# A change to a kernel

A Trainium2 kernel in Tile. Each change is traced through the code before it is run; then its result is given, and at the end why.

## The inputs

From the reference program:

~~~python
D_MODEL = 1024
BATCH = 1
SEQ = 256
DEPTH = 2
N_MIXERS = 2
N_NSA_LAYERS = (DEPTH + 1) // 2
N_DIFF_LAYERS = DEPTH // 2
HEAD_DIM = 64
ROPE_DIM = HEAD_DIM // 4
ROPE_THETA = 500000.0
NSA_HEADS = D_MODEL // HEAD_DIM
NSA_GROUPS = 4
NSA_HPG = NSA_HEADS // NSA_GROUPS
CMP_BLOCK = 32
CMP_STRIDE = 16
CMP_HIDDEN = 2 * HEAD_DIM
SEL_BLOCK = 64
SEL_TOPK = 16
WINDOW = 512
NSA_Q_CHUNK = 64
NSA_Q_W = NSA_HEADS * HEAD_DIM
NSA_KV_W = NSA_GROUPS * HEAD_DIM
NSA_IN = NSA_Q_W + 6 * NSA_KV_W + 3 * NSA_HEADS
DIFF_HEADS = D_MODEL // (2 * HEAD_DIM)
DIFF_V_DIM = 2 * HEAD_DIM
DIFF_W = DIFF_HEADS * 2 * HEAD_DIM
DIFF_IN = 3 * DIFF_W
ATT_BLOCK = 128
D_FF = 4 * D_MODEL
EPS = 1e-6
NEG_INF = -1e30
SEL_FORCE = 1e6
kernel_name = "hybrid_nsa_diffattn_adaln_trunk"
~~~

The reference program's inputs, by name, type and shape:

~~~text
x: float32 [1, 256, 1024]
c: float32 [1, 1024]
positions: int32 [1, 256]
ln_mix_g: float32 [2, 1024]
ln_mlp_g: float32 [2, 1024]
w_ada: float32 [2, 1024, 6144]
b_ada: float32 [2, 6144]
w_mlp_in: float32 [2, 1024, 4096]
w_mlp_out: float32 [2, 4096, 1024]
nsa_w_in: float32 [1, 1024, 2608]
nsa_b_gate: float32 [1, 48]
nsa_q_gain: float32 [1, 64]
nsa_k_gain: float32 [1, 3, 64]
nsa_pe_k: float32 [1, 32, 64]
nsa_w_ck1: float32 [1, 2048, 128]
nsa_w_ck2: float32 [1, 128, 64]
nsa_pe_v: float32 [1, 32, 64]
nsa_w_cv1: float32 [1, 2048, 128]
nsa_w_cv2: float32 [1, 128, 64]
nsa_w_out: float32 [1, 1024, 1024]
diff_w_in: float32 [1, 1024, 3072]
diff_q_gain: float32 [1, 64]
diff_k_gain: float32 [1, 64]
diff_lq1: float32 [1, 64]
diff_lk1: float32 [1, 64]
diff_lq2: float32 [1, 64]
diff_lk2: float32 [1, 64]
diff_subln_g: float32 [1, 128]
diff_w_out: float32 [1, 1024, 1024]
~~~

## The kernel

This version passes the check below. Parts that the changes do not touch are left out, as marked.

~~~python
import math
from contextlib import ExitStack
import concourse.bass as bass
import concourse.tile as tile
from concourse import mybir
from concourse._compat import with_exitstack
F32 = mybir.dt.float32
F32R = mybir.dt.float32r
BF16 = mybir.dt.bfloat16
I32 = mybir.dt.int32
AF = mybir.ActivationFunctionType
ALU = mybir.AluOpType
AX = mybir.AxisListType
PSUM = bass.MemoryType.PSUM
P = 128
D = 1024
KT = D // P
S = 256
DFF = 4096
EPS = 1e-6
# ... lines 21 to 27 left out
def body(ctx: ExitStack, tc: tile.TileContext, a):
    nc = tc.nc
    vec, act, pool, pe = nc.vector, nc.scalar, nc.gpsimd, nc.tensor
    cp = ctx.enter_context(tc.tile_pool(name="cp", bufs=1))
    wp = ctx.enter_context(tc.tile_pool(name="wp", bufs=1))
    tp = ctx.enter_context(tc.tile_pool(name="tp", bufs=1))
    ap_ = ctx.enter_context(tc.tile_pool(name="ap", bufs=1))
# ... lines 35 to 46 stand in the diff
        return w4("z4", F32R).rearrange("p (i s) -> p i s", i=4)
    def small(shape, name, bufs=3, dt=F32):
        return sp.tile(shape, dt, name=name, tag=name, bufs=bufs)
    def split(h, l, src):
        act.copy(h, src)
        vec.tensor_tensor(l, src, h.bitcast(F32), op=ALU.subtract)
    def mm3(out, x, w, start, stop):
        pe.matmul(out, x[0], w[0], start=start, stop=False, skip_group_check=True)
        pe.matmul(out, x[0], w[1], start=False, stop=False, skip_group_check=True)
        pe.matmul(out, x[1], w[0], start=False, stop=stop, skip_group_check=True)
# ... lines 57 to 62 stand in the diff
            f = next(g, None)
            if f is not None:
                yield f
    def chain(*gens):
        for g in gens:
            yield from g
# ... lines 69 to 109 left out
    def run_late(hold):
        while late:
            ada_pe(*late.pop(0), hold, "sc")
    def ada_pe(rs, n, fin, hold, tag="tr"):
        m = n // P
        ps = bank(tag)
        for k in range(KT):
            c = k % 4
            w = rs[k * m // KT].rearrange("p (k n) -> p k n", n=n)[:, k % (KT // m)]
            pe.matmul(ps[32 * c : 32 * c + 32, 0:n], condz[:, k], w, start=k < 4, stop=k >= 4,
                      skip_group_check=True, tile_position=(0, 32 * c))
        acc = tmp()[:, 0:n]
        act.copy(acc, ps[:, 0:n])
        if hold is None:
# ... lines 124 to 129 stand in the diff
            pend.pop(0)()
    def do_unit(u, hold=None):
        kind, i = units[u][0:2]
        if kind == "w":
            flush()
        issue(i + ahead_dma[0])
        r = raws.pop(i)
        if kind == "w":
            n = units[u][2]
            pos["split"] += 1
            hi, lo = halves[0][pos["split"] % len(halves[0])]
            h, l = (w4(x, F32R)[:, 0:n] for x in ("wh", "wl"))
# ... lines 142 to 151 left out
        elif kind == "p":
            n = units[u][3]
            rs = [r] + [raws.pop(i + j) for j in range(1, n // P)]
# ... lines 155 to 158 left out
        else:
            _, _, st, k, fin, with_pool = units[u]
            with tc.high_priority(-50):
# ... lines 162 to 165 left out
                    vec.tensor_scalar(st["acc"], r, c, None, op0=ALU.mult)
                elif with_pool:
                    vec.tensor_scalar(r, r, c, None, op0=ALU.mult)
                    pool.tensor_tensor(st["acc"], st["acc"], r, op=ALU.add)
                else:
                    vec.scalar_tensor_tensor(st["acc"], r, c, st["acc"], op0=ALU.mult, op1=ALU.add)
            if k == KT - 1:
                fin(st["acc"])
    def done_to(u, hold=None):
        while pos["unit"] <= u:
            pos["unit"] += 1
            do_unit(pos["unit"] - 1, hold)
    def use(u, only=False):
        ahead = look[0] if only else 0
        for v in range(u, len(units)):
            if units[v][0] == "w":
# ... lines 182 to 187 stand in the diff
        h, l = done.pop(u)
        return lambda c, w: (h[:, c : c + w], l[:, c : c + w])
    def weave(side, fill):
        for n in side:
            for _ in range(n or 0):
                next(fill, None)
        for _ in fill:
            pass
    first = cp.tile([P, P + 8], F32, name="first")
    ident, invf = first[:, 0:P], first[:, P : P + 8]
    consts = cp.tile([P, 256 + 34 + 8], F32, name="consts")
    stage = [small([P, 512], "qn", 2) for _ in range(2)]
# ... lines 200 to 222 left out
    nhalf = cp.tile([P, 1], F32, name="nhalf")
# ... lines 224 to 231 left out
    def rsqrt_mean(ss, w, shape, name, bufs=3):
        m, r, t = (small(shape, name + c, bufs) for c in "mrt")
        vec.tensor_scalar(m, ss, 1.0 / w, EPS, op0=ALU.mult, op1=ALU.add)
        act.activation(t, m, AF.Ln)
        act.activation(r, t, AF.Exp, scale=-0.5)
        vec.tensor_tensor(t, r, r, op=ALU.mult)
        vec.tensor_tensor(t, t, m, op=ALU.mult)
        vec.tensor_scalar(t, t, -0.5, 1.5, op0=ALU.mult, op1=ALU.add)
        vec.tensor_tensor(r, r, t, op=ALU.mult)
        return r
    warm = bank("sc")
    def keep_warm(n):
        for _ in range(n):
# ... lines 245 to 252 left out
    act.activation(cex, ccol, AF.Exp, scale=-1.0)
    act.preload_act_table_set("trig_and_small")
    vec.tensor_scalar(cex, cex, 1.0, None, op0=ALU.add)
    vec.reciprocal(cex, cex)
    cond = cp.tile([P, 8], F32, name="cond")
    vec.tensor_tensor(cond, ccol, cex, op=ALU.mult)
# ... lines 259 to 269 left out
    gates_row = {}
    def ada_cols_pe(acc, bk=None):
# ... lines 272 to 280 left out
        bk = bank()
# ... lines 282 to 299 left out
    def set_scale(l, m, k0, cs):
        n = cs.shape[1]
        b0 = 48 * l + 24 * m + 8 + k0
        c0 = 96 + 16 * m + 8 * l + k0
# ... lines 304 to 310 left out
    def gate_bias(l, m):
        g = cp.tile([P, D], F32, name="g", tag="g", bufs=1)
        c0 = (2 + 3 * m) * D
# ... lines 314 to 316 left out
        bk = bank()
        pe.matmul(bk, onesP, acc, start=True, stop=True)
        ns = slice(n * 512, (n + 1) * 512)
        vec.tensor_tensor(g[:, ns], bk, g[:, ns], op=ALU.add)
    def fin_gate(l, m):
        def f(acc):
            c0 = (2 + 3 * m) * D
            b = small([P, 256], "gb", 1)
            pool.memset(b, 0.0)
            nc.gpsimd.dma_start(b.rearrange("(c r) n -> c r n", c=4)[:, 0], a["b_ada"][l, c0 : c0 + D].rearrange("(c n) -> c n", c=4))
            bk = bank()
            for c in range(4):
                pe.matmul(bk[32 * c : 32 * c + 32, 0:256], onesP[:, 0:32], acc[:, 256 * c : 256 * c + 256], start=True,
                          stop=True, skip_group_check=True, tile_position=(0, 32 * c))
            row = tmp()[:, 0:256]
            vec.tensor_tensor(row, bk[:, 0:256], b, op=ALU.add)
            d = dp.tile([4, 256], F32, name="grow")
            nc.gpsimd.dma_start(d, row.rearrange("(c r) n -> c r n", c=4)[:, 0])
            g = cp.tile([P, D], F32, name="g", tag="g", bufs=1)
            nc.gpsimd.dma_start(g, d.rearrange("(o c) n -> o (c n)", o=1).to_broadcast([P, D]))
            gates_row[l, m] = g
        return f
    def fin_gate_pe(l, m):
        def f(acc):
            g = gate_bias(l, m)
            for n in range(2):
                gate_half(g, n, acc[:, n * 512 : (n + 1) * 512])
            gates_row[l, m] = g
        return f
    def plan_part_pe(l, m, j, late=False):
        g = {}
        def src(n):
            c0 = (3 * m + j) * D + 512 * n
            return lambda i: [(k2, a["w_ada"][l, 256 * i : 256 * i + 256, c0 : c0 + 512]
                               .rearrange("(k p) n -> p k n", p=P))]
        def fin(n):
            def f(acc, bk=None):
                if j < 2:
                    (set_shift, set_scale)[j](l, m, 4 * n, ada_cols_pe(acc))
                    return
                if n == 0:
                    g[0] = gate_bias(l, m)
                gate_half(g[0], n, acc)
                gates_row[l, m] = g[0]
            return f
        return [lambda n=n: plan_ada_pe(src(n), fin(n), late=late) for n in range(2)]
# ... lines 363 to 365 left out
    w_in = a["nsa_w_in"].rearrange("o (k p) n -> p (o k) n", p=P)
# ... lines 367 to 369 left out
    def plan_rows(src3, c0, parts=((),) * 4):
        us = []
        for i in range(4):
            us.append(plan((k2, src3[:, 2 * i : 2 * i + 2, c0 : c0 + 512])))
            for q in parts[i]:
                q()
        return us
    def plan_nsa_out(f, n, e):
        return plan(*[((lambda r, h=h: k2(r[64 * h : 64 * h + 64])), w_no[f, h, :, 2 * e : 2 * e + 2, n * 512 : (n + 1) * 512])
                      for h in range(2)])
    def plan_diff_out(f, n, e):
        return plan((k2, w_do[:, f, 2 * e : 2 * e + 2, n * 512 : (n + 1) * 512]))
    U = {}
    for k in range(KT):
        plan_first(k)
        U["first", k] = len(units) - 1
# ... lines 386 to 407 stand in the diff
        NB = DFF // 512
        def up(b):
            for f2 in range(2):
                c0 = b * 512 + f2 * 256
                U["up", l, b, f2] = []
                for e in range(2):
                    U["up", l, b, f2].append(plan((k4, w1[:, 4 * e : 4 * e + 4, c0 : c0 + 256])))
                    yield
        def down(b):
            for n in range(2):
                U["dn", l, b, n] = []
# ... lines 419 to 430 left out
        for _ in parts:
            pass
        for _ in down(NB - 1):
# ... lines 434 to 441 left out
    for nm, c0, i in (("q", 0, 0), ("k", 1536, 1), ("q", 512, 1), ("v", 2048, 0), ("v", 2560, 1)):
# ... lines 443 to 478 left out
        bk = bank()
# ... lines 480 to 488 left out
    vec.tensor_scalar(kk, ang, INV2PI, RND, op0=ALU.mult, op1=ALU.add)
    vec.tensor_scalar(kk, kk, RND, None, op0=ALU.subtract)
# ... lines 491 to 494 left out
    vec.tensor_tensor(aab, aab, ang, op=ALU.max)
# ... lines 496 to 515 left out
    for r0, n, src in ((33, 1, a["nsa_q_gain"]), (34, 3, a["nsa_k_gain"].rearrange("o j d -> (o j) d")),
                       (37, 1, a["diff_q_gain"]), (38, 1, a["diff_k_gain"])):
        nc.gpsimd.dma_start(rows[r0 : r0 + n, :].rearrange("p (h d) -> p h d", h=2),
                            src[:, None, :].to_broadcast([n, 2, 64]))
    gbg = cp.tile([P, 128], F32, name="gbg")
    for c0, src in ((0, a["nsa_q_gain"][:, 0:16]), (16, a["nsa_k_gain"][0, 1:2, 0:16]), (32, a["nsa_k_gain"][0, 2:3, 0:16]),
                    (48, a["diff_q_gain"][:, 0:16]), (64, a["diff_k_gain"][:, 0:16]), (80, a["nsa_b_gate"])):
        n = src.shape[1]
# ... lines 524 to 531 stand in the diff
        i = act.activation(hk, hk, AF.Identity, scale=modA[0, 0][:, k : k + 1], bias=modB[0, 0][:, k : k + 1])
        split(hh[:, k], hl[:, k], hk)
        return i
    def kv_products(k):
        wu = [done.pop(u) for u in U["kv", k]]
# ... lines 537 to 540 left out
        for bk, c0 in ((b_kc, 0), (b_vc, 256)):
# ... lines 542 to 544 left out
        for t in range(2):
            ts = slice(t * P, (t + 1) * P)
# ... lines 547 to 554 left out
        for bk, copy in ((b_kc, vec.tensor_copy), (b_vc, act.copy)):
# ... lines 556 to 581 left out
    grot = cp.tile([P, 5], F32, name="grot")
    identb = cp.tile([P, P], BF16, name="identb")
# ... lines 584 to 638 left out
    gq_full, gk0 = cols[:, 33:34], cols[:, 34:35]
    startup.close()
    ctx.enter_context(tc.issue_after(ld_i.ins))
    def rope(q, j, t, nh):
        q2 = q[:, :, 0:16].rearrange("p h (r f) -> p h r f", r=2)
        A = small([P, 8, 2, 8], "ropeA", 1)[:, 0:nh]
        B = small([P, 8, 2, 8], "ropeB", 1)[:, 0:nh]
        for o, cs in ((A, 0), (B, 1)):
            vec.tensor_tensor(o, q2, csg[:, j, cs, t][:, None, :, :].to_broadcast([P, nh, 2, 8]), op=ALU.mult)
        vec.tensor_tensor(q[:, :, 0:8], A[:, :, 0], B[:, :, 1], op=ALU.subtract)
# ... lines 649 to 663 stand in the diff
                for h in range(2):
                    vec.tensor_tensor(qh.rearrange("p (i h) d -> p h i d", h=2)[:, h], src[:, 4 * h : 4 * h + 4],
                                      r[:, 4 * h : 4 * h + 4, None].to_broadcast([P, 4, 64]), op=ALU.mult)
            else:
                vec.tensor_tensor(qh, src, r[:, :, None].to_broadcast([P, nh, 64]), op=ALU.mult)
            qs.append(q)
        yield fill
        if plain is not None:
            for t, q in enumerate(qs):
# ... lines 673 to 676 left out
        for t, q in enumerate(qs):
            rope(q.rearrange("p (h d) -> p h d", d=64), j, t, nh)
        yield fill
        for t, q in enumerate(qs):
            bk = bank()
            for i in range(n // P):
                pe.transpose(bk[:, i * P : (i + 1) * P], q[:, i * P : (i + 1) * P], ident)
            finish(t, bk)
    def to_q4(dst, gain):
        def f(t, bk):
            n = dst.shape[1]
            act.activation(dst[:, :, t * P : (t + 1) * P], bk[:, 0 : n * P].rearrange("p (i s) -> p i s", i=n), AF.Copy,
# ... lines 689 to 695 stand in the diff
            for k in range(KT):
# ... lines 697 to 703 stand in the diff
                for k2 in range(2):
                    k = 2 * e + k2
                    for t in range(2):
                        ts = slice(t * P, (t + 1) * P)
                        mm3(bks[t], (hh[:, k, ts], hl[:, k, ts]), w(k2 * 512, 512), k == 0, k == KT - 1)
# ... lines 709 to 716 stand in the diff
    pool.memset(kcbd, 0.0)
# ... lines 718 to 724 stand in the diff
        for t in range(2):
            gz = small([P, 48], "gz", 2)
            vec.tensor_tensor(gz, b_v[t][:, 256:304], bg, op=ALU.add)
            act.activation(gz, gz, AF.Exp, scale=-1.0)
            vec.tensor_scalar(gz, gz, 1.0, None, op0=ALU.add)
            vec.reciprocal(gates[:, t].rearrange("p h j -> p (h j)"), gz)
            vec.tensor_scalar(gcmp[:, t], gates[:, t, :, 0], rowm[:, t : t + 1], None, op0=ALU.mult)
        yield 0
    def compress():
# ... lines 734 to 750 left out
        vec.tensor_scalar(he, he, 1.0, None, op0=ALU.add)
# ... lines 752 to 754 left out
        tb = bank()
        pe.transpose(tb[:, 0:P], he, ident)
        hid = small([P, 4, 16], "hid", 1)
        vec.tensor_copy(hid.rearrange("p g c -> p (g c)"), tb[:, 0:64])
        hidv = tmp()[:, 0:256].rearrange("p (q i c) -> p q i c", q=2, i=4)
        vec.tensor_copy(hidv, tb[:, 64:P].rearrange("p (q c) -> p q c", q=2)[:, :, None, :].to_broadcast([P, 2, 4, 32]))
        yield 1
        kb = bank()
        for h in range(2):
            pe.matmul(kb[64 * h : 64 * h + 64, 0:32], w2c[0], hid.rearrange("p (gp h) c -> p h gp c", h=2)[:, h],
                      start=True, stop=True, skip_group_check=True)
        sq = small([P, 32], "csq", 1)
        act.activation(sq, kb[:, 0:32], AF.Square)
# ... lines 768 to 774 stand in the diff
        sb = bank()
        pe.matmul(sb[:, 0:32], bdones, sq, start=True, stop=True)
        rr = rsqrt_mean(sb[:, 0:32], 64, [P, 32], "cr", 1)
        for h in range(2):
            ps_ = slice(64 * h, 64 * h + 64)
# ... lines 780 to 782 left out
    zs = []
    def cmp_branch(hf, qC):
        bk = bank()
        for i in range(4):
            pe.matmul(bk[32 * i : 32 * i + 32, 0:256], kcbd[:, hf].rearrange("p h c -> p (h c)"), qC[:, i], start=True,
                      stop=True, skip_group_check=True, tile_position=(0, 32 * i))
        sT = tmp()[:, 0:256]
        act.copy(sT, bk[:, 0:256])
        bk = bank()
        for t in range(2):
            pe.transpose(bk[:, t * P : (t + 1) * P], sT[:, t * P : (t + 1) * P], ident)
        sc = tmp()[:, 0:256].rearrange("p (t e c) -> p t e c", t=2, e=8)
        bv = bk[:, 0:256].rearrange("p (t e c) -> p t e c", t=2, e=8)
        mx = small([P, 2, 8], "cmx", 2)
        for t in range(2):
            vec.tensor_tensor(sc[:, t], bv[:, t], mcmp[:, t][:, None, :].to_broadcast([P, 8, 16]), op=ALU.add)
        vec.reduce_max(mx, sc, axis=AX.X)
        vec.tensor_tensor(sc, sc, mx[:, :, :, None].to_broadcast([P, 2, 8, 16]), op=ALU.subtract)
        act.activation(sc, sc, AF.Exp, scale=0.125)
        sm = small([P, 2, 8], "csm", 2)
        vec.reduce_sum(sm, sc, axis=AX.X)
        vec.reciprocal(sm, sm)
        gv = gcmp[:, :, 8 * hf : 8 * hf + 8].rearrange("p t (h i) -> p t i h", h=2)
        smv = sm.rearrange("p t (i h) -> p t i h", h=2)
        for t in range(2):
            vec.tensor_tensor(smv[:, t], smv[:, t], gv[:, t], op=ALU.mult)
        vec.tensor_tensor(sc, sc, sm[:, :, :, None].to_broadcast([P, 2, 8, 16]), op=ALU.mult)
        yield 1 - hf
        bk = bank()
        for t in range(2):
            pe.transpose(bk[:, t * P : (t + 1) * P], sc[:, t].rearrange("p e c -> p (e c)"), ident)
        pc = small([P, S], "pcT", 2)
        act.copy(pc, bk[:, 0:256])
# ... lines 816 to 941 stand in the diff
        return bks, first(), second()
    def residual(t, c0, cn, bk, g):
        ns = slice(c0, c0 + cn)
        y = tmp()[:, 0:cn]
        vec.tensor_tensor(y, bk, g[:, ns], op=ALU.mult)
        vec.tensor_tensor(xt[:, t, ns], xt[:, t, ns], y, op=ALU.add)
    def prenorm(l, m, t, ss):
        xh = norm_rows(t, ss)
        ts = slice(t * P, (t + 1) * P)
        yield
        for q in range(2):
# ... lines 953 to 956 left out
            for j in range(4):
# ... lines 958 to 962 left out
                act.activation(h4[:, j], bk[:, j * P : (j + 1) * P], AF.Identity, scale=modA[l, m][:, k : k + 1],
                               bias=modB[l, m][:, k : k + 1])
            yield
            qs = slice(4 * q, 4 * q + 4)
            vec.tensor_copy(hh[:, qs, ts], h4)
            vec.tensor_tensor(hl[:, qs, ts], h4, hh[:, qs, ts].bitcast(F32), op=ALU.subtract)
            yield
    def sublayer_end(steps, bks, g, l, m, nxt, hold):
        flush()
        pre = {}
# ... lines 973 to 979 stand in the diff
        for i, (t, n) in enumerate(steps):
            if i < 3:
                done_to(nxt[i])
            else:
                next(pre[0])
            res(t, n)
            if i in (1, 2):
                next(pre[0])
        for _ in pre[0]:
            pass
        done_to(nxt[-1])
# ... lines 991 to 1000 stand in the diff
            s2 = tmp()
            act.activation(s2, r, AF.Square)
            return s2
        def up_first(nb):
            zs = [(z4(), z4()) for _ in range(nb)]
            hid.update(enumerate(zs))
            ws = {}
            def products(b, t):
                ts = slice(t * P, (t + 1) * P)
                if t == 0:
                    ws[b] = [[use(u) for u in U["up", l, b, f2]] for f2 in range(2)]
# ... lines 1012 to 1017 left out
            def back(b, t, s2):
                ts = slice(t * P, (t + 1) * P)
                tb = bank()
# ... lines 1021 to 1023 left out
            prev = None
            for t in range(2):
                for b in range(nb):
# ... lines 1027 to 1029 left out
                    prev = (b, t, s2)
            back(*prev)
        def up(b):
            zh, zl = z4(), z4()
            bks = [bank("sc") for _ in range(2)]
            for f2 in range(2):
                for e, u in enumerate(U["up", l, b, f2]):
                    w = use(u)
                    for k4_ in range(4):
                        k = 4 * e + k4_
                        for f in range(2):
                            mm3(bks[f2][:, f * S : (f + 1) * S], w(k4_ * 256 + f * P, P), (hh[:, k], hl[:, k]),
                                k == 0 and f == 0, k == KT - 1)
                fs = slice(2 * f2, 2 * f2 + 2)
                split(zh[:, fs].rearrange("p f s -> p (f s)"), zl[:, fs].rearrange("p f s -> p (f s)"),
                      relu2(bks[f2]))
            hid[b] = (zh, zl)
# ... lines 1047 to 1053 stand in the diff
            for n in range(2):
                for e, u in enumerate(U["dn", l, b, n]):
                    w = use(u)
                    for t in range(2):
                        down_part(b, zs, t, n, e, w)
        def last():
            zs = hid.pop(NB - 1)
            ws = [[use(u, True) for u in U["dn", l, NB - 1, n]] for n in range(2)]
            for t in range(2):
                for n in range(2):
                    if l == 0 or t * n == 0:
                        for e in range(2):
                            down_part(NB - 1, zs, t, n, e, ws[n][e])
                        yield t, n
# ... lines 1068 to 1080 stand in the diff
        nb = 2
        up_first(nb)
        while held:
            held.pop(0)()
        for b in range(1, NB):
            if b >= nb:
                up(b)
# ... lines 1088 to 1106 stand in the diff
    look[0], ahead_dma[0] = 6, 8
    halves[0] = [(vec.tensor_copy, pool), (act.copy, vec), (act.copy, pool), (act.copy, vec)]
    o4 = [(z4(), z4()) for _ in range(2)]
    lp = small([64, 2], "lp", 1)
    vec.tensor_tensor(lp, cols[0:64, 40:42], cols[0:64, 42:44], op=ALU.mult)
    lps = bank()
    pe.matmul(lps[:, 0:2], onesP[0:64, :], lp, start=True, stop=True)
    le = small([P, 2], "le", 1)
    act.activation(le, lps[:, 0:2], AF.Exp)
    nlam = cp.tile([P, 1], F32, name="nlam")
    vec.tensor_tensor(nlam, le[:, 0:1], le[:, 1:2], op=ALU.subtract)
    vec.tensor_scalar(nlam, nlam, LAM_INIT, -1.0, op0=ALU.add, op1=ALU.mult)
    class Head:
# ... lines 1120 to 1141 stand in the diff
        def trans(s):
            tb = bank()
            for e in range(3):
                pe.transpose(tb[:, e * P : (e + 1) * P], s.pr[:, 0, e * P : (e + 1) * P], ident)
            s.pt = small([P, 384], "pT", 4)
            act.copy(s.pt, tb[:, 0:384])
        def values(s):
            ob = bank()
            hs = slice(s.h * P, (s.h + 1) * P)
            pe.matmul(ob[:, 0:P], s.pt[:, 0:P], vt[0][:, hs], start=True, stop=True)
            pe.matmul(ob[:, P:S], s.pt[:, P : 2 * P], vt[0][:, hs], start=True, stop=False)
            pe.matmul(ob[:, P:S], s.pt[:, 2 * P : 3 * P], vt[1][:, hs], start=False, stop=True)
            sq = tmp()[:, 0:P]
            ss = small([P, 2], "dss")
            for t in range(2):
                act.activation(sq, ob[:, t * P : (t + 1) * P], AF.Square, accum_out=ss[:, t : t + 1])
            m, r = small([P, 2], "dnm2"), small([P, 2], "dnr")
            vec.scalar_tensor_tensor(m, ss, 1.0 / 128, s.cf[:, 1], op0=ALU.mult, op1=ALU.add)
            pool.tensor_tensor(r, m, nhalf.to_broadcast([P, 2]), op=ALU.pow)
            s.on = small([P, 512], "qn", 2)[:, 0:256].rearrange("p (t d) -> p t d", t=2)
            for t in range(2):
                vec.tensor_scalar(s.on[:, t], ob[:, t * P : (t + 1) * P], r[:, t : t + 1], None, op0=ALU.mult)
        def finish(s):
            bk = bank()
            for t in range(2):
                pe.transpose(bk[:, t * P : (t + 1) * P], s.on[:, t], ident)
            oh, ol = (z[:, s.i] for z in o4[s.h // 4])
            act.activation(oh, bk[:, 0:256], AF.Copy, scale=subg)
            vec.scalar_tensor_tensor(ol, bk[:, 0:256], subg, oh.bitcast(F32), op0=ALU.mult, op1=ALU.subtract)
    hs = [Head(h) for h in range(8)]
# ... lines 1172 to 1183 left out
    kTs = [q4(), q4()]
    vt = [w4("vt") for _ in range(2)]
    bk0 = proj_first(U["dk", 0])
    while held:
        held.pop(0)()
    bq0, gq = proj_rows(U["dq", 0])
    weave(head_norms(bk0, 4, 8, to_q4(kTs[0], grot[:, 4:5])), gq)
    bufs = {("q", 0): bq0, ("k", 0): bk0}
    qTs = [q4(), q4()]
    def after(nm, j):
        b = bufs[nm, j]
        if nm == "v":
            return v_evac(j, b)
        i, dst = (4, kTs[j]) if nm == "k" else (3, qTs[j])
        return head_norms(b, i, 8, to_q4(dst, grot[:, i : i + 1]))
    last = "q", 0
    for nm, j, side in (("k", 1, ""), ("q", 1, ". S0 E0 . S1 C0 T0 E1"), ("v", 0, "S2 C1 T1 E2 . S3 C2 T2 E3"),
                        ("v", 1, "C3 T3 S4 . V0 S5 E4 . F0 V1 C4 T4 E5 . V2 F1 S6 E6 C5 T5")):
        bufs[nm, j], g = proj_rows(U["d" + nm, j])
        weave(chain(after(*last), heads(side)), g)
        last = nm, j
    bks, first, second = out_proj(o4, U["do", 0], U["do", 1])
    weave(chain(after(*last), heads("F2 V3 S7 E7 C6 T6 . F3 V4 C7 T7 . F4 V5 . V6 F5 V7 F6 F7")), first)
    sublayer_end(second, bks, (1, 0), 1, 1, U["up", 1, 0, 0] + U["up", 1, 0, 1], held)
    acc, last = mlp(1)
    ov = a["out"].rearrange("o (t p) d -> p (o t) d", p=P)
# ... lines 1210 to 1216 stand in the diff
def shape_constants():
    import numpy as np
    c = np.zeros((P, 384 + 8 + 34 + 8), np.float32)
    c[:, 0:128] = np.eye(P)
    c[:, 128:136] = np.float32(500000.0) ** (-np.arange(0, 16, 2, dtype=np.float32) / np.float32(16))
# ... lines 1222 to 1237 left out
def kernel(**inputs):
# ... lines 1239 to 1243 left out
    def add(name, arr):
# ... lines 1245 to 1255 left out
~~~

## The check

Each version is built for the chip and then run in the instruction-level simulator with its race detector on. The run must end, and the outputs must be finite and agree with the reference within bounds. A version can fail by a data race, a semaphore race, a deadlock, NaN or inf, wrong values, a read of memory that it has not written, or a refusal by the build. The simulator fills memory that was never written with NaN and refuses most reads of bytes that still belong to an earlier tile. Tile gives a tile its slot at its first write; tiles of one tag take their slots in the order in which the code first writes them, while other ready work may be reordered; a deadlock over slots is found when the kernel is built.

## Change 1, to the kernel above

~~~diff
--- before.py
+++ after.py
@@ -35,12 +35,19 @@
     sp = ctx.enter_context(tc.tile_pool(name="sp", bufs=1))
     pp = ctx.enter_context(tc.tile_pool(name="pp", bufs=1, space=PSUM))
     dp = ctx.enter_context(tc.tile_pool(name="dp", bufs=3, space=bass.MemoryType.DRAM))
+    sc_banks = pp.tile([P, 2, 512], F32, name="sc")
+    sc_next = [0]
     def bank(tag="tr"):
-        return pp.tile([P, 512], F32, name=tag, tag=tag, bufs={"acc": 4, "sc": 2, "tr": 2}[tag])
+        if tag == "sc":
+            sc_next[0] += 1
+            return sc_banks[:, sc_next[0] % 2]
+        return pp.tile([P, 512], F32, name=tag, tag=tag, bufs=2)
+    def acc2():
+        return pp.tile([P, 2, 512], F32, name="acc", tag="acc", bufs=2)
     def tmp():
         return tp.tile([P, 512], F32, name="t", tag="t", bufs=6)
     def w4(name, dt=F32):
-        return wp.tile([P, 1024], dt, name=name, tag="w", bufs=32)
+        return wp.tile([P, 1024], dt, name=name, tag="w", bufs=31)
     def q4():
         return w4("q4").rearrange("p (i s) -> p i s", i=4)
     def z4():
@@ -57,6 +64,7 @@
     look, ahead_dma = [3], [16]
     items, units = [], []
     pos = {"dma": 0, "unit": 0, "split": 0}
+    fence = [None]
     halves = [[(act.copy, vec)]]
     def take(g, n):
         for _ in range(n):
@@ -124,6 +132,13 @@
             fin(acc)
         else:
             hold.append(lambda: fin(acc, ps[:, n:]))
+    def ada_steps():
+        hold = []
+        for u in U["ada"]:
+            done_to(u, hold)
+            yield
+            while hold:
+                hold.pop(0)()
     pend = []
     def flush():
         while pend:
@@ -182,6 +197,8 @@
                 ahead += 1
                 if v > u and ahead > look[0] - 1:
                     break
+            if v == fence[0]:
+                break
             done_to(v)
             if only:
                 break
@@ -386,22 +403,19 @@
         U["kv", k] = [plan((lambda r, n=n: r[:, 0:n], w_in[:, k, c0 : c0 + n]), n=n)
                       for c0, n in ((1024, 1024), (2048, 560))]
     U["q", 0] = plan_rows(w_in, 0)
+    U["q", 1] = plan_rows(w_in, 512)
+    U["ada"] = []
     dg = plan_part(0, 0, 2)
-    later = plan_part_pe(0, 1, 0) + plan_part_pe(0, 1, 1)
-    def others(i):
-        if i in (3, 4, 5, 6):
-            later.pop(0)()
-        for _ in take(dg, (0, 1, 1, 1, 2, 2, 2, 2)[i]):
+    for f in plan_part_pe(0, 1, 0) + plan_part_pe(0, 1, 1):
+        for _ in take(dg, 2):
             pass
-    U["q", 1] = plan_rows(w_in, 512, [[lambda i=i: others(i)] for i in range(4)])
-    U["o", 0], U["o", 1] = [], []
-    for n in range(2):
-        for e in range(2):
-            U["o", 0].append(plan_nsa_out(0, n, e))
-            others(4 + 2 * n + e)
-    for n in range(2):
-        for e in range(2):
-            U["o", 1].append(plan_nsa_out(1, n, e))
+        U["ada"].append(len(units) - 1)
+        f()
+        U["ada"].append(len(units) - 1)
+    for _ in dg:
+        pass
+    U["o", 0] = [plan_nsa_out(0, n, e) for n in range(2) for e in range(2)]
+    U["o", 1] = [plan_nsa_out(1, n, e) for n in range(2) for e in range(2)]
     def plan_mlp(l, extra):
         w1 = a["w_mlp_in"][l].rearrange("(k p) n -> p k n", p=P)
         w2 = a["w_mlp_out"][l].rearrange("(f p) n -> p f n", p=P)
@@ -524,8 +538,9 @@
         nc.gpsimd.dma_start(gbg[:, c0 : c0 + n], src.to_broadcast([P, n]))
     for j, n in enumerate(("diff_lq1", "diff_lq2", "diff_lk1", "diff_lk2")):
         nc.gpsimd.dma_start(rows[40 + j : 41 + j, 0:64], a[n])
-    b_kc, b_vc, b_ks = bank("acc"), bank("acc"), bank("acc")
-    b_m = [bank("acc"), bank("sc")]
+    b_c, b_s = acc2(), acc2()
+    b_kc, b_vc, b_ks = b_c[:, 0], b_c[:, 1], b_s[:, 0]
+    b_m = [b_s[:, 1], bank("sc")]
     b_v = [bank("sc"), bank("tr")]
     def modulate(k):
         hk = hf4[k // 4][:, k % 4]
@@ -649,15 +664,17 @@
         vec.tensor_tensor(q[:, :, 8:16], A[:, :, 1], B[:, :, 0], op=ALU.add)
     def head_norms(blocks, j, nh, finish, perm=False, plain=None, fill=1):
         n = nh * 64
-        rs, qs = [], []
-        for b in blocks:
+        qs = []
+        ss, rs = (small([P, 2, nh], f"{c}{nh}", 2) for c in ("hns", "hnr"))
+        for t, b in enumerate(blocks):
             sq = tmp()[:, 0:n]
             act.activation(sq, b, AF.Square)
-            ss = small([P, 8], "hns")[:, 0:nh]
-            vec.reduce_sum(ss, sq.rearrange("p (h d) -> p h d", d=64), axis=AX.X)
-            rs.append(rsqrt_mean(ss, 64, [P, nh], f"hn{nh}"))
+            vec.reduce_sum(ss[:, t], sq.rearrange("p (h d) -> p h d", d=64), axis=AX.X)
+        vec.tensor_scalar(ss, ss, 1.0 / 64, EPS, op0=ALU.mult, op1=ALU.add)
+        pool.tensor_tensor(rs, ss, nhalf[:, :, None].to_broadcast([P, 2, nh]), op=ALU.pow)
         yield fill
-        for b, r in zip(blocks, rs):
+        for t, b in enumerate(blocks):
+            r = rs[:, t]
             q = small([P, 512], "qn", 2)[:, 0:n]
             qh, src = (z.rearrange("p (h d) -> p h d", d=64) for z in (q, b))
             if perm:
@@ -689,7 +706,8 @@
                            scale=gain)
         return f
     def proj_first(us):
-        bks = [bank("acc") for _ in range(2)]
+        b2 = acc2()
+        bks = [b2[:, t] for t in range(2)]
         ws = [use(u) for u in us]
         for t in range(2):
             ts = slice(t * P, (t + 1) * P)
@@ -697,7 +715,8 @@
                 mm3(bks[t], (hh[:, k, ts], hl[:, k, ts]), ws[k // 2](k % 2 * 512, 512), k == 0, k == KT - 1)
         return bks
     def proj_rows(us):
-        bks = [bank("acc") for _ in range(2)]
+        b2 = acc2()
+        bks = [b2[:, t] for t in range(2)]
         def steps():
             for e, u in enumerate(us):
                 w = use(u)
@@ -709,8 +728,10 @@
                 yield
         return bks, steps()
     kT = w4("kT").rearrange("p (b g s) -> p b g s", b=2, g=2)
-    vt = [w4("vt") for _ in range(2)]
-    vcp = [v[:, 512:1024].rearrange("p (g i d) -> p g i d", g=2, i=4) for v in vt]
+    va = cp.tile([P, 2, 8, 65], F32, name="va")
+    pool.memset(va[:, :, :, 64], 1.0)
+    vc = w4("vc").rearrange("p (q e d) -> p q e d", q=2, e=8)
+    vcp = [vc[:, q].rearrange("p (g i) d -> p g i d", g=2) for q in range(2)]
     gates = cp.tile([P, 2, 16, 3], F32, name="gates")
     gcmp = cp.tile([P, 2, 16], F32, name="gcmp")
     kcbd = cp.tile([P, 2, 2, 16], F32, name="kcbd")
@@ -718,7 +739,7 @@
     for br in range(2):
         for t in range(2):
             vps = b_m[t][:, 0:256] if br == 0 else b_v[t][:, 0:256]
-            act.copy(vt[t][:, 256 * br : 256 * br + 256], vps)
+            act.copy(va[:, t, 4 * br : 4 * br + 4, 0:64], vps.rearrange("p (g d) -> p g d", g=4))
     def kv_post():
         yield from head_norms([b_ks[:, 0:256], b_ks[:, 256:512]], 1, 4, to_q4(kT[:, 0], grot[:, 1:2]))
         yield from head_norms([b_m[0][:, 256:512], b_m[1][:, 256:512]], 2, 4, to_q4(kT[:, 1], grot[:, 2:3]))
@@ -768,7 +789,7 @@
         for gp in range(2):
             vb = bank()
             pe.matmul(vb[:, 0:64], hidv[:, gp].rearrange("p i c -> p (i c)"), w2c[1], start=True, stop=True)
-            vec.tensor_tensor(vt[gp][:, 512:1024].rearrange("p (e d) -> p e d", e=8),
+            vec.tensor_tensor(vc[:, gp],
                               vb[:, 0:64][:, None, :].to_broadcast([P, 8, 64]),
                               own[:, :, None].to_broadcast([P, 8, 64]), op=ALU.mult)
         yield 1
@@ -816,126 +837,119 @@
         pcs[hf] = pc
     pcs = {}
     T2 = ((0, slice(0, 128)), (1, slice(128, 384)))
-    def score_banks(q, k, tag):
-        bks = [bank(tag)[:, 0:384] for _ in range(2)]
-        for bk in bks:
-            pe.matmul(bk.rearrange("p (e s) -> p e s", e=3)[:, 0:3:2], identb,
+    def scores(bks, q, k):
+        for h in range(2):
+            pe.matmul(bks[:, h, 0:384].rearrange("p (e s) -> p e s", e=3)[:, 0:3:2], identb,
                       maskb[:, None, :].to_broadcast([P, 2, P]), start=True, stop=False, skip_group_check=True)
         for t, sl in T2:
-            for h, bk in enumerate(bks):
+            for h in range(2):
                 hs = slice(64 * h, 64 * h + 64)
-                pe.matmul(bk[:, sl], q[hs, t * P : (t + 1) * P], k[hs, 0 : (t + 1) * P], start=False, stop=True,
+                pe.matmul(bks[:, h, sl], q[hs, t * P : (t + 1) * P], k[hs, 0 : (t + 1) * P], start=False, stop=True,
                           skip_group_check=True)
-        return bks
     def row_max(bks, nm):
-        for h, bk in enumerate(bks):
-            vec.tensor_reduce(nm[:, h], bk.rearrange("p (e s) -> p e s", e=3), axis=AX.X, op=ALU.max, negate=True)
-        vec.tensor_tensor(nm[:, :, 1], nm[:, :, 1], nm[:, :, 2], op=ALU.min)
-    def exp_rows(bks, pr, nm, sm):
-        for h, bk in enumerate(bks):
+        for t, sl in T2:
+            vec.tensor_reduce(nm[:, t], bks[:, :, sl], axis=AX.X, op=ALU.max, negate=True)
+    def exp_rows(bks, pr, nm, sm=None):
+        for h in range(2):
             for t, sl in T2:
-                act.activation(pr[:, h, sl], bk[:, sl], AF.Exp, bias=nm[:, h, t : t + 1], accum_out=sm[:, h, t : t + 1])
+                kw = {} if sm is None else dict(accum_out=sm[:, t, h : h + 1])
+                act.activation(pr[:, h, sl], bks[:, h, sl], AF.Exp, bias=nm[:, t, h : h + 1], **kw)
     class Pair:
-        def __init__(s, hf, i, qT):
-            s.hf, s.i, s.qT = hf, i, qT
-            s.nm, s.sm = small([P, 2, 2, 3], "nm"), small([P, 2, 2, 2], "sm")
+        def __init__(s, hf, i):
+            s.hf, s.i = hf, i
+            s.nm = small([P, 2, 2, 2], "nm")
             s.pr = ap_.tile([P, 2, 2, 384], F32, name="pr", tag="pr", bufs=2)
             s.pts, s.bks = {}, {}
         def scores(s, br):
-            s.bks[br] = score_banks(s.qT[:, s.i], kT[:, br, s.hf], ("sc", "acc")[br])
+            s.bks[br] = acc2() if br else sc_banks
+            scores(s.bks[br], qTs[s.hf][:, s.i], kT[:, br, s.hf])
             row_max(s.bks[br], s.nm[:, br])
         def exps(s, br):
-            exp_rows(s.bks.pop(br), s.pr[:, br], s.nm[:, br], s.sm[:, br])
-        def norms(s, br):
-            vec.reciprocal(s.sm[:, br], s.sm[:, br])
-        def scale(s, br, h):
-            head = 8 * s.hf + 4 * h + s.i
-            for t, sl in T2:
-                pool.tensor_scalar(s.pr[:, br, h, sl], s.pr[:, br, h, sl], s.sm[:, br, h, t : t + 1],
-                                   gates[:, t, head, 1 + br : 2 + br], op0=ALU.mult, op1=ALU.mult)
-        def trans(s, br, h):
-            tb = bank()
-            for e in range(3):
-                pe.transpose(tb[:, e * P : (e + 1) * P], s.pr[:, br, h, e * P : (e + 1) * P], ident)
-            pt = small([P, 384], "pT", 4)
-            (act.copy, vec.tensor_copy)[h](pt, tb[:, 0:384])
-            s.pts[br, h] = pt
-        def values(s, oh, ol):
-            ob = bank()
-            g0 = 2 * s.hf
+            exp_rows(s.bks.pop(br), s.pr[:, br], s.nm[:, br])
+        def trans(s, br):
+            for h in range(2):
+                tb = bank()
+                for e in range(3):
+                    pe.transpose(tb[:, e * P : (e + 1) * P], s.pr[:, br, h, e * P : (e + 1) * P], ident)
+                pt = small([P, 384], "pT", 4)
+                (act.copy, vec.tensor_copy)[h](pt, tb[:, 0:384])
+                s.pts[br, h] = pt
+        def values(s):
+            ob = acc2()
+            ov = ob[:, :, 0:260].rearrange("p t (e d) -> p t e d", d=65)
             for br in range(2):
                 for h in range(2):
-                    vs = slice(256 * br + 64 * (g0 + h), 256 * br + 64 * (g0 + h) + 64)
-                    pe.matmul(ob[64 * h : 64 * h + 64, 0:256], vt[0][:, vs], s.pts[br, h][:, 0:256], start=br == 0,
-                              stop=False, skip_group_check=True)
-                for h in range(2):
-                    vs = slice(256 * br + 64 * (g0 + h), 256 * br + 64 * (g0 + h) + 64)
-                    pe.matmul(ob[64 * h : 64 * h + 64, P:S], vt[1][:, vs], s.pts[br, h][:, 256:384], start=False,
-                              stop=False, skip_group_check=True)
+                    e = 2 * br + h
+                    g = 4 * br + 2 * s.hf + h
+                    pt = s.pts[br, h]
+                    for t, kt, b in ((0, 0, 0), (1, 0, 1), (1, 1, 2)):
+                        pe.matmul(ov[:, t, e], pt[:, b * P : (b + 1) * P], va[:, kt, g], start=kt == 0 and e == 0,
+                                  stop=kt == t, skip_group_check=True)
+            rs = small([P, 2, 2, 2], "rs")
+            r3 = rs.rearrange("p t b h -> p t (b h)")
+            vec.reciprocal(r3, ov[:, :, :, 64])
+            a0 = 8 * s.hf + s.i
+            vec.tensor_tensor(rs, rs, gates[:, :, a0 : a0 + 5 : 4, 1:3].rearrange("p t h b -> p t b h"), op=ALU.mult)
+            s.on = tmp().rearrange("p (t e d) -> p t e d", t=2, e=4)
+            for t in range(2):
+                vec.tensor_tensor(s.on[:, t], ov[:, t, :, 0:64], r3[:, t, :, None].to_broadcast([P, 4, 64]), op=ALU.mult)
+        def finish(s):
+            bk = bank()
             for h in range(2):
-                pe.matmul(ob[64 * h : 64 * h + 64, 0:256], vcp[s.hf][:, h, s.i], pcs[s.hf], start=False, stop=True,
+                pe.matmul(bk[64 * h : 64 * h + 64, 0:256], vcp[s.hf][:, h, s.i], pcs[s.hf], start=True, stop=False,
                           skip_group_check=True)
-            split(oh[:, s.i], ol[:, s.i], ob[:, 0:256])
-    def pairs(hf, qT, prev=None):
-        for i in range(4):
-            cur = Pair(hf, i, qT)
-            cur.scores(0)
-            yield 0
-            if prev is not None:
-                for h in range(2):
-                    prev.scale(0, h)
-                    prev.trans(0, h)
-            cur.scores(1)
-            cur.exps(0)
-            yield 1 if hf == 0 or i > 0 else 0
-            if prev is not None:
-                for h in range(2):
-                    prev.scale(1, h)
-                    prev.trans(1, h)
-                yield 0
-                prev.values(*o4[prev.hf])
-            cur.exps(1)
-            cur.norms(0)
-            cur.norms(1)
-            prev = cur
-        left.append(prev)
-    def drain(prev):
-        yield 1
-        for br in range(2):
-            for h in range(2):
-                prev.scale(br, h)
-                prev.trans(br, h)
-        yield 1
-        prev.values(*o4[prev.hf])
-    left = []
-    def drain_last():
-        yield from drain(left.pop())
-    def out_proj(o, us0, us1, half=False):
-        bks = [[None, None], [None, None]]
+            for t in range(2):
+                for br in range(2):
+                    pe.matmul(bk[:, t * P : (t + 1) * P], s.on[:, t, 2 * br : 2 * br + 2].rearrange("p e d -> p (e d)"),
+                              ident, start=False, stop=br == 1, skip_group_check=True)
+            split(o4[s.hf][0][:, s.i], o4[s.hf][1][:, s.i], bk[:, 0:256])
+    def pairs():
+        prev = last = None
+        for n in range(9):
+            cur = Pair(n // 4, n % 4) if n < 8 else None
+            if cur:
+                cur.scores(0)
+            if prev:
+                prev.trans(0)
+            yield 1
+            if cur:
+                cur.exps(0)
+                cur.scores(1)
+            if prev:
+                prev.trans(1)
+            yield 1
+            if cur:
+                cur.exps(1)
+            if last:
+                last.finish()
+            if prev:
+                prev.values()
+            yield 1
+            prev, last = cur, prev
+        last.finish()
+    def out_proj(o, us0, us1, by_t=False):
+        bks = [None, None]
         def one(f, n, e, w, t):
-            if bks[t][n] is None:
-                bks[t][n] = bank("acc")
+            if bks[t] is None:
+                bks[t] = acc2()
             for i in (2 * e, 2 * e + 1):
                 ts = slice(t * P, (t + 1) * P)
-                mm3(bks[t][n], (o[f][0][:, i, ts], o[f][1][:, i, ts]), w((i - 2 * e) * 512, 512), f == 0 and i == 0,
+                mm3(bks[t][:, n], (o[f][0][:, i, ts], o[f][1][:, i, ts]), w((i - 2 * e) * 512, 512), f == 0 and i == 0,
                     f == 1 and i == 3)
         def first():
-            for j, u in enumerate(us0):
-                n, e = (j // 2, j % 2) if half else (j % 2, j // 2)
-                if half and n == 1:
-                    break
-                w = use(u)
-                for t in range(2):
-                    one(0, n, e, w, t)
-                yield
+            ws = {}
+            for t0 in range(2 if by_t else 1):
+                for j, u in enumerate(us0):
+                    n, e = (j // 2, j % 2) if by_t else (j % 2, j // 2)
+                    if t0 == 0:
+                        ws[j] = use(u, by_t)
+                    for t in ((t0,) if by_t else range(2)):
+                        one(0, n, e, ws[j], t)
+                    yield
         def second():
-            ws0 = [use(u, True) for u in us0[2:]] if half else []
             ws = [use(u, True) for u in us1]
             for t in range(2):
                 for n in range(2):
-                    if n == 1:
-                        for e, w in enumerate(ws0):
-                            one(0, n, e, w, t)
                     for e in range(2):
                         one(1, n, e, ws[2 * n + e], t)
                     yield t, n
@@ -973,7 +987,7 @@
         def res(t, n):
             if n == 0:
                 pre[t] = small([P, 2, 2], "lnss")
-            residual(t, 512 * n, 512, bks[t][n], gates_row[g])
+            residual(t, 512 * n, 512, bks[t][:, n], gates_row[g])
             sum_sq(t, n, pre[t])
             if n == 1:
                 pre[t] = prenorm(l, m, t, pre[t])
@@ -991,10 +1005,11 @@
         run_late(hold)
         for _ in pre[1]:
             pass
+    tail = []
     def mlp(l):
         NB = DFF // 512
         hid = {}
-        acc = [[bank("acc") for _ in range(2)] for _ in range(2)]
+        acc = [acc2(), acc2()]
         def relu2(bk):
             r = tmp()
             act.activation(r, bk, AF.Relu)
@@ -1047,7 +1062,7 @@
         def down_part(b, zs, t, n, e, w):
             ts = slice(t * P, (t + 1) * P)
             for f in (2 * e, 2 * e + 1):
-                mm3(acc[t][n], (zs[0][:, f, ts], zs[1][:, f, ts]), w((f - 2 * e) * 512, 512), b == 0 and f == 0,
+                mm3(acc[t][:, n], (zs[0][:, f, ts], zs[1][:, f, ts]), w((f - 2 * e) * 512, 512), b == 0 and f == 0,
                     b == NB - 1 and f == 3)
         def down(b):
             zs = hid.pop(b)
@@ -1068,13 +1083,13 @@
                         continue
                     ts = slice(P, S)
                     rest = bank("sc")[:, 0:256]
-                    for c0, out in ((0, acc[1][1][:, 0:256]), (256, rest)):
+                    for c0, out in ((0, acc[1][:, 1, 0:256]), (256, rest)):
                         for f in range(4):
                             mm3(out, (zs[0][:, f, ts], zs[1][:, f, ts]), ws[1][f // 2](f % 2 * 512 + c0, 256),
                                 c0 > 0 and f == 0, f == 3)
                         if c0 == 0:
                             yield t, n
-                    acc[1].append(rest)
+                    tail.append(rest)
                     yield t, 2
         look[0], ahead_dma[0] = 6, 14
         halves[0] = [(act.copy, pool), (act.copy, vec), (act.copy, vec)]
@@ -1088,19 +1103,21 @@
             down(b - 1)
         return acc, last()
     look[0], ahead_dma[0] = 4, 10
-    halves[0] = [(act.copy, pool), (vec.tensor_copy, vec)]
+    halves[0] = [(act.copy, vec)]
+    fence[0] = U["q", 1][3] + 1
     bq0, g0 = proj_rows(U["q", 0])
     cg = compress()
     weave(chain(kv_post(), take(cg, 9)), g0)
     o4 = [(z4(), z4()) for _ in range(2)]
+    qTs, qCs = [q4(), q4()], [q4(), q4()]
+    def queries(bq, hf, fill):
+        return head_norms(bq, 0, 8, to_q4(qTs[hf], grot[:, 0:1]), True, to_q4(qCs[hf], gq_full), fill)
     bq1, g1 = proj_rows(U["q", 1])
-    qT0, qC0 = q4(), q4()
-    weave(chain(head_norms(bq0, 0, 8, to_q4(qT0, grot[:, 0:1]), True, to_q4(qC0, gq_full)), cg, cmp_branch(0, qC0),
-                pairs(0, qT0)), g1)
-    qT1, qC1 = q4(), q4()
+    weave(chain(queries(bq0, 0, 1), cg, cmp_branch(0, qCs[0])), g1)
+    prs = pairs()
+    weave(take(prs, 24), chain(queries(bq1, 1, 0), cmp_branch(1, qCs[1]), ada_steps()))
     bks, first, second = out_proj(o4, U["o", 0], U["o", 1], True)
-    weave(chain(head_norms(bq1, 0, 8, to_q4(qT1, grot[:, 0:1]), True, to_q4(qC1, gq_full), 0), cmp_branch(1, qC1),
-                pairs(1, qT1, left.pop()), drain_last()), first)
+    weave(prs, first)
     sublayer_end(second, bks, (0, 0), 0, 1, U["up", 0, 0, 0] + U["up", 0, 0, 1], held)
     acc, last = mlp(0)
     sublayer_end(last, acc, (0, 1), 1, 0, U["dk", 0], held)
@@ -1120,22 +1137,22 @@
         def __init__(s, h):
             s.h, s.i = h, h % 4
         def scores(s):
-            s.nm, s.sm = small([P, 2, 3], "dnm", 4), small([P, 2, 2], "dsm", 4)
+            s.nm, s.sm = small([P, 2, 2], "dnm", 4), small([P, 2, 2], "dsm", 4)
             s.cf = small([P, 2, 2], "dcf", 4)
             if s.h % 2 == 0:
                 s.two = ap_.tile([P, 2, 2, 384], F32, name="pr", tag="pr", bufs=2)
             else:
                 s.two = hs[s.h - 1].two
             s.pr = s.two[:, s.h % 2]
-            s.bks = score_banks(qTs[s.h // 4][:, s.i], kTs[s.h // 4][:, s.i], "sc")
-            row_max(s.bks, s.nm)
+            scores(sc_banks, qTs[s.h // 4][:, s.i], kTs[s.h // 4][:, s.i])
+            row_max(sc_banks, s.nm)
         def exps(s):
-            exp_rows(s.bks, s.pr, s.nm, s.sm)
+            exp_rows(sc_banks, s.pr, s.nm, s.sm)
         def combine(s):
             r, e = s.cf[:, 0], s.cf[:, 1]
-            vec.reciprocal(r, s.sm[:, 1])
-            vec.scalar_tensor_tensor(r, r, nlam, s.sm[:, 0], op0=ALU.mult, op1=ALU.mult)
-            vec.scalar_tensor_tensor(e, s.sm[:, 0], EPS, s.sm[:, 0], op0=ALU.mult, op1=ALU.mult)
+            vec.reciprocal(r, s.sm[:, :, 1])
+            vec.scalar_tensor_tensor(r, r, nlam, s.sm[:, :, 0], op0=ALU.mult, op1=ALU.mult)
+            vec.scalar_tensor_tensor(e, s.sm[:, :, 0], EPS, s.sm[:, :, 0], op0=ALU.mult, op1=ALU.mult)
             for t, sl in T2:
                 vec.scalar_tensor_tensor(s.pr[:, 0, sl], s.pr[:, 1, sl], r[:, t : t + 1], s.pr[:, 0, sl],
                                          op0=ALU.mult, op1=ALU.add)
@@ -1210,7 +1227,7 @@
     flush()
     for t, n in last:
         c0, cn = (768, 256) if n == 2 else (512 * n, 512)
-        residual(t, c0, cn, acc[t][n], gates_row[1, 1])
+        residual(t, c0, cn, tail[0] if n == 2 else acc[t][:, n], gates_row[1, 1])
         if (t, n) == (1, 1):
             cn = 256
         (nc.scalar if n == 2 else nc.sync).dma_start(ov[:, t, c0 : c0 + cn], xt[:, t, c0 : c0 + cn])
~~~

### Trace

1. Hunks in order.
- `sc_banks` becomes one PSUM tile of two banks that is never re-allocated; `bank("sc")` alternates its slices. `acc2()` gives two-bank tiles, bufs=2. Tag "w" goes from 32 to 31.
- `fence`, `ada_steps` and the `use` break; unit order around `U["q",1]` and `U["ada"]`.
- `b_kc`, `b_vc`, `b_ks`, `b_m[0]` become `acc2` slices.
- `head_norms` uses one `ss`/`rs` pair and a Pool pow with `nhalf`.
- `proj_first` and `proj_rows` use `acc2`.
- `va` [P,2,8,65] with a ones column; `vc` replaces part of `vt`.
- `scores`, `row_max`, `exp_rows`, `Pair` and `pairs` are rewritten; `out_proj` gains `by_t`.
- `residual`, the `mlp` accumulators and `tail` are re-indexed; main-line weaves change.
- `Head` uses `sc_banks` directly, and `s.bks` is gone.

2. PSUM space. sc takes 2 banks, acc 2×2 = 4, tr 2: 8 banks of 2 KiB, which is the whole of PSUM. It fits exactly.

3. Do the score matmuls start correctly? The mask matmul with `start=True` writes columns 0:128 and 256:384 of `bks[:, h]` and clears the bits of that whole bank. Then t=0 adds to 0:128, and t=1 writes 128:384, where 128:256 has clear bits and is overwritten while 256:384 adds. The Trainium skill's page "PSUM — Partial Sum Buffer" states this per-column rule. `row_max` reduces [P,2,128] and [P,2,256] into `nm[:, t]`, indexed (t,h); `exp_rows` reads `nm[:, t, h : h + 1]`. The indices agree.

4. `Pair.values`. For e=0, kt=0, both t=0 and t=1 have `start=True`, in banks `ob[:,0]` and `ob[:,1]`. For e=1..3 the columns 65e..65e+64 have clear bits, so kt=0 overwrites; (t=1,kt=1) then adds with block b=2. The last column is 259, inside 512. g = 4·br+2·hf+h matches `va[:, t, 4 * br : 4 * br + 4, 0:64]`. Column 64 is written by `pool.memset(va[:, :, :, 64], 1.0)`, so it yields the softmax sum. `gates[:, :, a0 : a0 + 5 : 4, 1:3]` takes heads a0 and a0+4; the largest is a0=11, end 16, within bounds. Its three free steps (48, 1, 12) do not merge; the three 3-D patterns listed for `s3s3d3_tt` leave room if the partition is not counted. This is a small build risk.

5. `finish` in `Pair`. Two `start=True` matmuls cover partitions 0–63 and 64–127, which are different quadrants, over columns 0:256. The four `ident` matmuls then add over all 128 partitions. `pcs[1]` and `qTs[1]` come from fill steps; by n=4 twelve steps have passed, and pair 4 needs `qTs[1]` only then. By the printed yields the queries need a handful. This closes.

6. acc rotation in the first attention. Each trip takes one tile in `scores(1)`, read by `exps(1)`, then one in `values`. At n=8 the order is `bks[0]` (first fill step), pair 7's `values`, then `bks[1]` at fill step five, since `by_t` runs four t=0 steps first. Pair 7's `values` tile is read by its own multiply before that. Two slots suffice.

7. `s.on` lives in tmp from `values` to the following trip's `finish`, three fill steps later. Visible takers in between are one `ada_pe` tile per "p" unit, against five other slots. The bodies of `ada_cols_pe` and of some units are left out, so only the printed takers are counted; no shortage shows.

8. `bank("sc")` as slices of a lasting tile. Before, a new tile could not be written until the old one's last reader had finished, wherever that reader stood in the code. Now Tile sees one tensor, and orders a write only after the reads already traced. Question: does any holder read its bank after a later holder's writes in the code? `b_m[1]` and `b_v[0]` are two consecutive calls, so opposite banks, and are read in `kv_post`, before `pairs` starts. In `up`, two calls alternate and `relu2` reads both within the call. `rest` is the last sc holder. In `Pair`, trip n writes `scores(0)` and reads it in `exps(0)` after one yield; the fill steps there are `queries`, `cmp_branch` and `ada_steps`, whose printed banks are "tr". These close.

9. The same question for `Head`. Old: `s.bks = score_banks(..., "sc")`, then `exp_rows(s.bks, ...)`, so each head kept its own tiles. New: `scores(sc_banks, ...)` and `exp_rows(sc_banks, ...)`. The order is given by the side strings, which no hunk alters:
- `". S0 E0 . S1 C0 T0 E1"`: E0 before S1, E1 at the end. Fine.
- `"S2 C1 T1 E2 . S3 C2 T2 E3"`: each S is followed by its E. Fine.
- `"C3 T3 S4 . V0 S5 E4 . F0 V1 C4 T4 E5 . V2 F1 S6 E6 C5 T5"`: S4, then S5, then E4, then E5.

By hand: S4 fills both banks with head 4's scores and `row_max` puts head 4's negated maxima in `hs[4].nm`. S5 issues the mask matmul with `start=True` into both banks and writes head 5's scores over them; Tile orders this only after S4's reduces. E4 then reads `sc_banks`, which holds head 5's scores, with head 4's bias. E5 reads the same scores with the right bias.

In the old code S5's tiles needed the slots of head 4's tiles, so S5 waited for E4, which was ready and could be reordered ahead of it. That protection went with `s.bks`. The body of `heads` is left out; the tokens name the methods `scores`, `combine`, `trans`, `values`, `exps` and `finish` by initial, and nothing printed suggests sorting.

10. What follows from E4. `pr` of head 4 becomes exp(score5 − max4), with `sm` the sums of those same values. `combine` forms the ratio from these sums, so the result is close to head 5's attention map applied to head 4's values. The values stay finite unless the two heads' scores lie tens apart. All accesses are ordered by Tile and the memory has been written by the same tile, so neither the race detector nor the stale-bytes check has cause to fire. Head 4 is one of eight in the differential layer, over all 256 rows; the error passes through `o4[1]` into `out_proj` and the residual.

11. Remaining places. `acc[t][:, n]`, `bks[t][:, n]` and `tail[0]` are consistent with the new tiles. `head_norms` writes `ss[:, t]` for both t before the Pool op, and `nhalf` is an existing tile already used for pow in `Head.values`; both operands lie in SBUF. `fence` only limits look-ahead.

12. Weighing. The S4, S5, E4 order is a fault on every schedule, since Tile keeps the traced order of conflicting accesses to one tensor. The three-free-step operand and the tmp count are only possibilities. The forecast is finite but wrong output from differential head 4.

Verdict before the run: it gives wrong values (chance of passing: 8 in 100).

### Result

The version produced NaN or inf.

~~~text
NonfiniteError: dt.float32@sc_75_set:[[1024, 128], [1, 128]]_acted has 3 nonfinite elements, 0.018310546875%
~~~

## Trying a fix

Step 9's fault, not step 10's forecast. The row step 1024 is `sc_banks`, 128 columns is `exp_rows`' t=0 slice, and 3 of 16384 is the printed 0.0183%: likely head 5's scores overflowing above head 4's maxima. The string must put E4 before S5; no other printed S/E pair is crossed.

~~~diff
--- before.py
+++ after.py
@@ -1216,5 +1216,5 @@
     last = "q", 0
     for nm, j, side in (("k", 1, ""), ("q", 1, ". S0 E0 . S1 C0 T0 E1"), ("v", 0, "S2 C1 T1 E2 . S3 C2 T2 E3"),
-                        ("v", 1, "C3 T3 S4 . V0 S5 E4 . F0 V1 C4 T4 E5 . V2 F1 S6 E6 C5 T5")):
+                        ("v", 1, "C3 T3 S4 . V0 E4 S5 . F0 V1 C4 T4 E5 . V2 F1 S6 E6 C5 T5")):
         bufs[nm, j], g = proj_rows(U["d" + nm, j])
         weave(chain(after(*last), heads(side)), g)
~~~

E4 now stands before S5, so Tile makes head 5's mask matmuls wait for head 4's exponentials, and every bias meets its own scores. No tile is added; `pr` for heads 4 and 5 still follows T1, so no slot count changes. The remaining risk is a later fault hidden by the stop, for example in the last `mlp` or in `tail`, or an overwritten `sc` bank in a left-out line. Both seem less likely than a pass. Chance of passing: 85 in 100.

The patched version passed the check.

The pass confirms that putting `E4` before `S5` removes the failure; the patched version was not run on a chip. The message names no head, but by the strings `E4` is the only `exps` that reads another head's scores. The body of `heads` is left out; that it runs the tokens in their order is read from the strings, and the effect of the swap supports it. It cures the fault and gives up only the order `S5 E4`, in which head 5's matmuls came first. "The string must put E4 before S5" is too strong: separate score tiles, as in the first kernel, also cure it. `exps` still reads `sc_banks` by position alone.

## Why change 1 failed

Tile orders conflicting accesses to one tensor as the code writes them, so a read placed after a later writer gets that writer's data. Before the change, `score_banks` gave each head its own `bank("sc")` tiles, and these stayed held until `s.bks` was read. `sc_banks` is never released, so the string's order alone protects the scores. A chip is harmed too: the code itself makes `E4` read another head's scores.

The trace in hindsight. Step 9 found the cause; steps 10 and 12 chose the wrong symptom. Step 10 says "The values stay finite unless the two heads' scores lie tens apart", and step 12 drops the condition and forecasts finite output. No bound on the difference of two heads' scores was formed.

The printed code shows what was lost. `bias=nm[:, t, h : h + 1]` is meant to hold the negated maximum of the very scores being exponentiated, so that each exponent is at most 0. With another head's maximum nothing in `exp_rows` limits it, and fp32 exp overflows above about 88.7. The gains that set the score range are not printed, so the size could not be settled, but non-finite values deserved the higher rank.

Step 10's "close to head 5's attention map" also fails in any row whose sum becomes inf. The operand of three free steps in step 4 was named only as a risk; the patched version keeps it and builds.

To carry over. When rotating tiles become one fixed tensor, run the issue strings to see that each reader comes before the next writer. If a softmax then pairs scores with another row maximum, its exponent has no upper bound, so overflow must be weighed before merely wrong values.
